# A change to a kernel

A Trainium2 kernel in raw Bass. Each change is traced through the code before it is run; then its result is given, and at the end why.

## The inputs

From the reference program:

~~~python
D_MODEL = 1024
BATCH = 1
SEQ = 256
DEPTH = 1
N_MEM = 256
EPS = 1e-6
NEG = -1e30
A_HEADS = 16
A_HEAD_DIM = 64
A_WIDTH = A_HEADS * A_HEAD_DIM
MOBA_BLOCK = 256
MOBA_TOPK = 3
MOBA_Q_CHUNK = 32
ROPE_THETA = 10000.0
B_HEADS = 8
B_KEY_DIM = 128
B_VAL_DIM = D_MODEL // B_HEADS
B_KEY_WIDTH = B_HEADS * B_KEY_DIM
B_VAL_WIDTH = B_HEADS * B_VAL_DIM
HGRN_CHUNK = 64
X_HEADS = 4
X_HEAD_DIM = D_MODEL // X_HEADS
FFN_HIDDEN = ((8 * D_MODEL + 3 * 256 - 1) // (3 * 256)) * 256
IN_WIDTHS = (A_WIDTH, A_WIDTH, A_WIDTH, B_KEY_WIDTH, B_KEY_WIDTH, B_VAL_WIDTH, B_VAL_WIDTH, D_MODEL, D_MODEL)
IN_WIDTH = A_WIDTH * 3 + B_KEY_WIDTH * 2 + B_VAL_WIDTH * 2 + D_MODEL * 2
DEPTH_2 = 2
CTX_LEN = 256
GRID_W = 64
N_MIXERS = 2
N_LAYERS_A = (DEPTH_2 + 1) // 2
N_LAYERS_B = DEPTH_2 // 2
BRANCH_WIDTH = D_MODEL
DA_HEAD_DIM = 64
DA_HEADS = BRANCH_WIDTH // (2 * DA_HEAD_DIM)
DA_QK_WIDTH = DA_HEADS * 2 * DA_HEAD_DIM
DA_IN_WIDTH = 2 * DA_QK_WIDTH + 2 * BRANCH_WIDTH
def setup_inputs(seed=0):
    out = dict(first_inputs(seed))
    for name, value in second_inputs(seed + 1).items():
        if name != "x":
            out[name + "_2"] = value
    return out
def setup_inputs(seed=0):
    import zlib
    import numpy as np
    out = dict(_drawn_inputs(seed))
    spreads = {}
    factors = {'norm_mix_g': 5.298,
     'hgrn_lb_logits': 2.695,
     'hgrn_norm_g': 7.691,
     'norm_x_g': 8.0,
     'norm_mem_g': 8.0,
     'norm_ffn_g': 3.948,
     'final_norm_g': 2.808,
     'ada_b_2': 2.678,
     'post_g_2': 2.721,
     'a_subln_g_2': 3.35,
     'b_qk_g_2': 8.0}
    for name, (base, spread) in spreads.items():
        noise = np.random.default_rng([zlib.crc32(name.encode()), seed]).standard_normal(out[name].shape)
        drawn = base * np.exp(spread * noise) if base else spread * noise
        out[name] = __import__('jax').numpy.asarray(drawn.astype(out[name].dtype))
    for name, factor in factors.items():
        out[name] = (out[name] * factor).astype(out[name].dtype)
    return out
~~~

## The kernel

This version passes the check below. Parts that the changes do not touch are left out, as marked.

~~~python
import math
from contextlib import ExitStack
import numpy as np
import concourse.bass as bass
from concourse import mybir
F32 = mybir.dt.float32
F32R = mybir.dt.float32r
I32 = mybir.dt.int32
U32 = mybir.dt.uint32
ALU = mybir.AluOpType
ACT = mybir.ActivationFunctionType
AX_X = mybir.AxisListType.X
P = 128
T = 256
D = 1024
DT = D // P
# ... lines 17 to 43 left out
RAW, HL, LOOK = 7, 4, 3
NLIN = 3
def program(nc, dram, out_dram):
    ctx = ExitStack()
    with ctx:
        base = 16512
        SLAB = DT * T * 4
# ... lines 51 to 61 left out
        at[0] += 14 * SLAB
        def slab(name, i, shape, dt=F32, extra=0):
            return place(name, [P] + shape, dt, slab0 + i * SLAB + extra)
        probs = place("probs", [P, 4, 512])
        probsT = place("probsT", [P, 2, 512])
        rot = place("rot", [P, 2, 512])
        rstd = place("rstd", [P, 2, 512])
        sqr = place("sqr", [P, 2, 512])
        ms = place("ms", [P, 40, 4])
        rt = ms
        mhalf = place("mhalf", [P, 1])
        ident = place("ident", [P, P])
        ones = place("ones", [P, P])
        causal = place("causal", [P, 2 * P])
        hmask_at = at[0]
        hmask = place("hmask", [P, LEVELS, P], U32)
        tab2 = place("tab2", [P, 4, T], F32, hmask_at)
        cs1 = place("cs1", [P, 2, T])
        cols = place("cols", [P, NCOLS])
        ada = place("ada", [P, 48, 2])
        stat = place("stat", [P, 4, 4, 2])
        lbt = place("lbt", [P, 4, 8])
        lamt = place("lamt", [P, 6])
        coef = place("coef", [P, 4, 8])
        assert at[0] <= 229368, at[0]
        xT = slab("xT", 0, [DT, T])
        XH, XL = slab("XH", 1, [DT, T], F32R), slab("XL", 2, [DT, T], F32R)
        Q, K = slab("Q", 3, [DT, T]), slab("K", 4, [DT, T])
        V = slab("V", 5, [2, D])
        qb, fb, og = slab("qb", 6, [DT, T]), slab("fb", 7, [DT, T]), slab("og", 9, [DT, T])
        ib = slab("ib", 8, [2, D])
        ga, gb = slab("ga", 10, [DT, T]), slab("gb", 11, [DT, T])
        AH, AL = slab("AH", 12, [DT, T], F32R), slab("AL", 13, [DT, T], F32R)
        memT = slab("memT", 0, [DT, T])
        MH, ML = slab("MH", 1, [DT, T], F32R), slab("ML", 2, [DT, T], F32R)
        kh = slab("kh", 3, [DT, T])
        decF, decB = slab("decF", 4, [4, T]), slab("decB", 4, [4, T], F32, SLAB // 2)
        qk = [slab("qk0", 5, [2, 4, T]), slab("qk1", 12, [2, 4, T])]
        KX, VX = slab("KX", 13, [DT, T]), slab("VX", 0, [2, D])
        HH, HLo = slab("HH", 7, [DT, T], F32R), slab("HLo", 8, [DT, T], F32R)
# ... lines 102 to 107 stand in the diff
        X2, XC = slab("X2", 0, [DT, T]), slab("XC", 1, [DT, T])
        WH, WL = slab("WH", 12, [2, DT, T], F32R), slab("WL", 3, [2, DT, T], F32R)
        silu_c = slab("silu_c", 2, [DT, 32])
        adaT = slab("adaT", 0, [512])
        wideT = [slab("wideT0", 2, [4, 512]), slab("wideT1", 5, [4, 512])]
        Q2, K2 = slab("Q2", 10, [DT, 2 * T]), slab("K2", 8, [DT, 2 * T])
        V2 = slab("V2", 6, [4, D])
        ZH, ZL = slab("ZH", 8, [DT, 2 * T], F32R), slab("ZL", 6, [DT, 2 * T], F32R)
        Y2 = slab("Y2", 12, [DT, 2 * T])
        QB = slab("QB", 8, [DT, T])
        KB = slab("KB", 9, [GQ_KV, 2 * T])
        VB = slab("VB", 9, [4, GQ_KV * GQ_HD], F32, SLAB // 2)
        BH, BL = slab("BH", 6, [DT, T], F32R), slab("BL", 7, [DT, T], F32R)
        YB, ZB = slab("YB", 12, [DT, T]), slab("ZB", 13, [DT, T])
        W3H, W3L = slab("W3H", 10, [2, DT, T], F32R), slab("W3L", 3, [2, DT, T], F32R)
        sqr2 = slab("sqr2", 5, [4, T])
        def psum(name):
            return ctx.enter_context(nc.psum_tensor(name, [P, 512], F32))
        lin = [psum(f"lin{i}") for i in range(NLIN)]
        sc_bank = [psum("score0"), psum("score1")]
        pt_bank, o_bank, sum_bank = psum("pt_bank"), psum("o_bank"), psum("sum_bank")
        ada_bank = [sc_bank[0], sc_bank[1], pt_bank]
        hg_banks = [(sc_bank[0], sc_bank[1]), (pt_bank, o_bank)]
        def sem(name):
            return ctx.enter_context(nc.semaphore(name))
        w_landed = [sem(f"w_landed{i}") for i in range(RAW)]
        w_hi_ready, w_lo_ready = sem("w_hi_ready"), sem("w_lo_ready")
        w_used = sem("w_used")
        c_in, c_ready = sem("c_in"), sem("c_ready")
        ada_used, ada_out, ada_turned, ada_ready = (sem(n) for n in ("ada_used", "ada_out", "ada_turned", "ada_ready"))
        lin_out = [sem(f"lin_out{i}") for i in range(NLIN)]
        cols_in = sem("cols_in")
        pool_const = sem("pool_const")
        const_in, x_in, mem_in, x_again, ctx_in, tab_in = (sem(n) for n in
                                                            ("const_in", "x_in", "mem_in", "x_again", "ctx_in", "tab_in"))
        tables = sem("tables")
        tables_act = sem("tables_act")
        tables_pe = sem("tables_pe")
        sq_ready, sq_used = sem("sq_ready"), sem("sq_used")
        sq2_ready, sq2_used = sem("sq2_ready"), sem("sq2_used")
        ms_ready, rt_ready = sem("ms_ready"), sem("rt_ready")
        bc_ready, rstd_ready = sem("bc_ready"), sem("rstd_ready")
        op_hi, op_ready = sem("op_hi"), sem("op_ready")
        u_ready = sem("u_ready")
        res_ready = sem("res_ready")
        half_done = sem("half_done")
        gate_in, silu_done = sem("gate_in"), sem("silu_done")
        hg_dec, hg_k = sem("hg_dec"), sem("hg_k")
        rot_ready, roped = sem("rot_ready"), sem("roped")
        scored, maxed, exped, probs_ready = (sem(n) for n in ("scored", "maxed", "exped", "probs_ready"))
        transposed, pt_ready, pv_done, heads_out = (sem(n) for n in ("transposed", "pt_ready", "pv_done", "heads_out"))
        gates_ready = sem("gates_ready")
        hg_qk, hg_scored, hg_taken, hg_att, hg_pv, hg_out = (sem(n) for n in
                                                             ("hg_qk", "hg_scored", "hg_taken", "hg_att", "hg_pv", "hg_out"))
        gate_used = sem("gate_used")
        silu_2 = sem("silu_2")
        dve_chain, act_chain = sem("dve_chain"), sem("act_chain")
        stored = sem("stored")
        def col(name, i=0):
            return cols[:, COLS[name][0] + i:COLS[name][0] + i + 1]
        def colr(name):
            a, n = COLS[name]
            return cols[:, a:a + n]
        steps = []
        tiles = []
        n_lin = [0]
        n_split = [0]
        n_z = [0]
        rot_uses = []
        stage_last = {}
        lin_of = {}
        pending = []
        defer = [False]
        def evac_pending():
            while pending:
                steps.append(("evac", pending.pop(0)))
        def lin_step(stage, t, kts, feat, op, width, evac, kind="split", part=None):
            pieces = []
            for tt in ([t] if feat else [t, t + 1]):
                k = 0
                while k < kts and part != 1:
                    n = min(DT, kts - k)
                    tile = {"stage": stage, "t": tt, "k": k, "n": n, "kind": kind, "i": len(tiles)}
                    tile["s"] = n_split[0]
                    n_split[0] += 1
                    tiles.append(tile)
                    pieces.append(tile)
                    k += n
            g = n_lin[0]
            n_lin[0] += 1
            stage_last[stage] = g
            slot = len(rot_uses)
            if evac[0] == "silu":
                rot_uses.append(("lin", g + 1))
                n_gate[0] += 1
            elif evac[0] == "zgate":
                n_z[0] += 1
                rot_uses.append(("z", n_z[0]))
            if part == 0:
                n_half[0] += 1
            pos = n_split[0]
            s = {"g": g, "pieces": pieces, "feat": feat, "op": op, "w": width, "evac": evac, "part": part,
                 "t": t, "stage": stage, "pos": pos, "kind": kind, "kts": kts, "half": n_half[0],
                 "slot": slot, "z": n_z[0], "gate": n_gate[0], "first_slot": None if feat or kind != "split" else (pos - 2) % HL}
            assert feat or (pos % 2 == 0)
            if evac[0] == "qk3":
                s["sq"] = new_sq(evac[3], 0, None, width // P, 1)
                lin_sq[0] = s["sq"]
            s["later"] = defer[0]
            steps.append(("lin", s))
            lin_of[stage, t] = g
            if defer[0]:
                pending.append(s)
        def together(stage, ts):
            members = [s for kind, s in steps if kind == "lin" and (s["stage"], s["t"]) in [(stage, t) for t in ts]]
            members = members[-len(ts):]
            for s in members:
                s["members"] = members
        def operand(H, L, wide=False, ops=None):
            return {"H": H, "L": L, "wide": wide, "ops": ops}
        def new_norm(n_in, W, bank=None):
            n = n_norm[0]
            n_norm[0] += 1
            return {"n": n, "inv": 1.0 / n_in, "w": W, "bank": bank or sum_bank, "own": bank is not None}
        def new_sq(N, k, src, tts, K):
            count = n_sq2 if N["own"] else n_sq
            m = count[0]
            count[0] += 1
            N["m"] = count[0]
            return {"N": N, "k": k, "src": src, "tts": tts, "K": K, "m": m}
        def own_sq(N, k, src, after):
            s = new_sq(N, k, src, N["w"] // P, DT)
            s["after"] = after
            steps.append(("sqa", s))
            own_late.append(s)
            assert len(own_late) <= 4
        def own_sums():
            while own_late:
                steps.append(("sqmm", own_late.pop(0)))
        def sq_step(N, k, src, K=DT, after=None, kind="sq"):
            s = new_sq(N, k, src, N["w"] // P, K)
            s["after"] = after
            s["pos"] = n_split[0]
            if kind == "sq":
                steps.append(("sq", s))
                return
            if k:
                steps.append(("sqmm", N["late"]))
            N["late"] = s
            steps.append(("sqa", s))
# ... lines 258 to 269 left out
        def gain_step(k, src, gain, H, L, after=None):
            n_op[0] += 1
            n_hi[0] += 1
            steps.append(("gain", {"k": k, "src": src, "gain": gain, "H": H, "L": L, "after": after, "op": n_op[0],
                                   "hi": n_hi[0], "pos": n_split[0]}))
        def shift_step(N, layer, st, src, H, L, pos=None):
            first = n_op[0]
            n_op[0] += DT
            n_hi[0] += DT
            for k in range(0, DT, 2):
                steps.append(("shift", {"N": N, "layer": layer, "st": st, "src": src, "H": H, "L": L, "op0": first,
# ... lines 281 to 295 left out
        def rope_step(dst, halves, cos, sin, after_g=None, after_res=None):
            steps.append(("rope", {"r": n_rope[0], "dst": dst, "half": halves, "cos": cos, "sin": sin,
                                   "after_g": after_g, "after_res": after_res, "slot": len(rot_uses)}))
# ... lines 299 to 301 left out
        def ada_some(k):
            for _ in range(k):
# ... lines 304 to 308 left out
                for half in range(2):
                    n = 2 * DT * g + 2 * kt + half
                    tile = {"stage": "ada", "t": n, "k": 0, "n": DT, "kind": "ada", "i": len(tiles), "a": n}
# ... lines 312 to 318 left out
        def attention(new_units, fill, fill_first=False):
            todo = []
            for cb in new_units:
                cb["c"] = len(combos)
                combos.append(cb)
                for u in cb["units"]:
                    u["u"] = len(units)
                    u["c"] = cb["c"]
                    u["bank"] = sc_bank[u["u"] % 2]
# ... lines 328 to 368 left out
        def feat8(stage, op, evac, width=T, kts=DT, fill=None):
            for t in range(8):
                lin_step(stage, t, kts, True, op, width, evac)
# ... lines 372 to 396 left out
        def head_a(h):
# ... lines 398 to 404 left out
            return {"units": [u], "blocks": [(0, 0), (128, 128), (256, 256)], "out": (r, 64),
                    "copies": [(slice(0, 384), probsT, slice(0, 384))],
                    "pv": [(0, 256, vh[0], (0, 256), True, False), (128, 128, vh[1], (256, 128), False, True)],
                    "first": h % 2 == 0, "last": h % 2 == 1,
# ... lines 409 to 412 left out
        def fill_w():
            for _ in range(3):
                if todo:
                    n, t, ev, feat = todo.pop(0)
                    lin_step(n, t, DT, feat, XW, T, ev)
# ... lines 418 to 449 left out
        for i in range(2 * ROUNDS):
# ... lines 451 to 454 left out
            if kv:
                n, t, ev, feat = kv.pop(0)
                lin_step(n, t, DT, feat, MW, T, ev)
# ... lines 458 to 480 left out
        def residual(stage, op, kts, gain, H, L, beside=None, ada_each=0):
            N = new_norm(D, T)
            ops = []
            for t in range(8):
                ada_some(ada_each)
                lin_step(stage, t, kts, True, op, T, ("add", hres))
                if t == 0 and beside:
                    beside()
                sq_step(N, t, hres[:, t, :], DT, ("g", lin_of[stage, t]), "late")
                if gain:
                    gain_step(t, hres[:, t, :], gain, H[:, t, :], L[:, t, :], ("g", n_lin[0] - 1))
                    ops.append(n_op[0])
            return N, operand(H, L, ops=ops) if gain else None
        def first_two(N, first, second):
            defer[0] = True
            first()
# ... lines 497 to 501 left out
        N3, op3 = residual("w_out", operand(GH, GL), DT, "norm_x", NH, NL)
# ... lines 503 to 509 left out
        def head_x(h):
# ... lines 511 to 518 left out
            return {"units": [u], "blocks": [(0, 0), (128, 256), (256, 128), (384, 384)], "out": (0, 128), "pv": pv,
                    "copies": [(slice(0, 512), probsT, slice(0, 512))], "first": True, "last": True,
# ... lines 521 to 527 left out
        N4, op4 = residual("wo_x", operand(CH, CL), DT, "norm_ffn", NH, NL)
        steps.append(("silu_c", {}))
        NP = [new_norm(D, T), new_norm(D, T)]
        for t in range(FT):
# ... lines 532 to 537 left out
            def gate():
                lin_step("gate", t, DT, True, op4, T, ("silu", None, N4))
            def up():
                lin_step("up", t, DT, True, op4, T, ("up", None, N4))
            if t == 0:
                first_two(N4, gate, up)
            else:
                gate()
                up()
# ... lines 547 to 571 left out
        def wide_2(stage, t, dst):
            lin_step(stage, t, DT, True, W2, 2 * T, ("act", dst))
# ... lines 574 to 586 left out
        def head_da(h):
            made = []
            vh = [V2[:, i, h * 128:h * 128 + 128] for i in range(4)]
            for part in range(3):
# ... lines 591 to 613 left out
                made.append({"units": us, "blocks": blocks, "out": (0, 128), "pv": pv, "copies": copies, "head": h,
                             "first": True, "last": True, "evac": ("copy", Q2[:, h, :], 512), "need_v": h // 2 * 2})
# ... lines 616 to 664 left out
        def gate_half(st, t):
            half = slice(st * T, (st + 1) * T)
            n_z[0] += 1
            rot_uses.append(("z", n_z[0]))
            steps.append(("zgate", {"t": t, "z": n_z[0], "slot": len(rot_uses) - 1, "g": lin_of["z_2", t], "w": T,
                                    "silu": n_z[0], "raw": K2[:, :, half], "O": Q2[:, :, half], "H": ZH[:, :, half],
                                    "L": ZL[:, :, half]}))
# ... lines 672 to 719 left out
        for t, N in enumerate(q_norms):
            N["bank"], N["col"] = pt_bank, 4 * t
# ... lines 722 to 756 left out
        def head_gq(h):
            kv_ = h // (GQ_HEADS // GQ_KV)
            made = []
            for part in range(2):
# ... lines 761 to 767 left out
                made.append({"units": [u], "blocks": [(kt * 128, kt * 128) for kt in range(4)], "out": (0, 128),
                             "pv": pv, "copies": [(slice(0, 512), wideT[h % 2][:, :, part * 128:part * 128 + 128], None)],
                             "head": h, "first": True, "last": True, "evac": ("copy", QB[:, h, :], T)})
# ... lines 771 to 773 left out
        def gate_3(t):
            n_z[0] += 1
            rot_uses.append(("z", n_z[0]))
            steps.append(("zgate", {"t": t, "z": n_z[0], "slot": len(rot_uses) - 1, "g": lin_of["z_3", t], "w": T,
                                    "silu": n_z[0], "raw": ZB, "O": QB, "H": BH, "L": BL, "heads": heads_gq + t + 1}))
# ... lines 779 to 822 left out
        w_out_pos = max(s["pos"] for k, s in steps if k == "lin" and s["stage"] == "w_out")
        def after_lin(eng, g):
            for b in range(NLIN):
                uses = len(range(b, g + 1, NLIN))
                if uses:
                    eng.wait_ge(lin_out[b], uses)
        def lin_done(eng, s):
            if s["part"] == 0:
                eng.wait_ge(half_done, s["half"])
            else:
                eng.wait_ge(w_used, s["pos"])
        def source_ready(eng, after, first):
# ... lines 835 to 842 left out
            elif after[0] == "g":
                after_lin(eng, after[1])
# ... lines 845 to 859 left out
        def rot_free(eng, slot):
            if slot >= 2:
                kind, n = rot_uses[slot - 2]
# ... lines 863 to 870 left out
        def _(sp):
            sp.dma_start(cols[:, :], dram["cols"]).then_inc(cols_in, 16)
            sp.dma_start(xT[:, :, :], dram["xT"]).then_inc(x_in, 16)
            for name, dst in (("positions", rot[:, 0, 0:T].bitcast(I32)), ("ident", ident[:, :]),
                              ("ones", ones[:, :]), ("causal", causal[:, :]), ("hmask", hmask[:, :, :])):
                sp.dma_start(dst, dram[name]).then_inc(const_in, 16)
            def load(tile):
# ... lines 878 to 886 left out
                sp.dma_start(raw[:, i % RAW, 0:n], dram[tile["stage"]][tile["t"], :, tile["k"] * P:tile["k"] * P + n])\
# ... lines 888 to 895 left out
        def _(pe):
# ... lines 897 to 911 left out
            def begin(s):
                begun.append(s["g"])
                products(s, range(DT // 2))
            def products(s, ks):
                g = s["g"]
                bank = lin[g % NLIN]
                if g >= NLIN:
                    pe.wait_ge(lin_out[g % NLIN], g // NLIN)
                if s["stage"] in ("br_attn", "wo_x"):
                    pe.wait_ge(heads_out, s["groups"])
                if s["stage"] == "w_out":
                    after_lin(pe, stage_last["br_hgrn"])
                if s["stage"] == "ffn_out":
                    after_lin(pe, stage_last["up"])
                op, W = s["op"], s["w"]
                H, L, wide = op["H"], op["L"], op["wide"]
                new = op["ops"] is not None and op not in seen_op
                if new:
                    seen_op.append(op)
                two_streams = len(H.shape) == 4
                def moving(X, k):
                    return (X[:, :, k, :] if wide else X[:, 0, k, :]) if two_streams else X[:, k, :]
                def tokens(X, k, tt):
                    if two_streams:
                        return X[:, tt // 2, k, tt % 2 * P:(tt % 2 + 1) * P]
                    return X[:, k, tt * P:(tt + 1) * P]
                for tile in s["pieces"]:
                    pe.wait_ge(w_hi_ready, tile["s"] + 1)
                    pe.wait_ge(w_lo_ready, tile["s"] + 1)
                    slot = tile["s"] % HL
                    if not s["feat"]:
                        continue
                    for k in range(tile["n"]) if ks is None else ks:
                        wh = w_hi[:, slot, k * P:(k + 1) * P]
                        wl = w_lo[:, slot, k * P:(k + 1) * P]
                        kk = tile["k"] + k
                        first, final = kk == 0, kk == s["kts"] - 1
                        if new:
# ... lines 950 to 957 stand in the diff
                if s["feat"]:
                    return
                slot = s["first_slot"]
                tts = range(2) if s["part"] is None else range(2 * s["part"], 2 * s["part"] + 2)
                for tt in tts:
                    o = bank[:, tt % 2 * 2 * P:(tt % 2 + 1) * 2 * P]
                    for k in range(DT):
                        wh = w_hi[:, slot:slot + 2, k * P:(k + 1) * P]
                        wl = w_lo[:, slot:slot + 2, k * P:(k + 1) * P]
                        xh, xl = tokens(H, k, tt), tokens(L, k, tt)
                        nc.tensor.matmul(o, xh, wh, start=(k == 0), stop=False)
                        nc.tensor.matmul(o, xh, wl, start=False, stop=False)
                        last = nc.tensor.matmul(o, xl, wh, start=False, stop=(k == DT - 1))
                if s["part"] == 0:
                    last.then_inc(half_done, 1)
                else:
                    last.then_inc(w_used, 2)
            def side_by_side(members):
                first = members[0]
                op, W = first["op"], first["w"]
                H, L, wide = op["H"], op["L"], op["wide"]
                if op["ops"] is not None:
                    seen_op.append(op)
                for s in members:
                    if s["g"] >= NLIN:
                        pe.wait_ge(lin_out[s["g"] % NLIN], s["g"] // NLIN)
                    pe.wait_ge(w_hi_ready, s["pieces"][0]["s"] + 1)
                    pe.wait_ge(w_lo_ready, s["pieces"][0]["s"] + 1)
                def moving(X, k):
                    if len(X.shape) == 4:
                        return X[:, :, k, :] if wide else X[:, 0, k, :]
                    return X[:, k, :]
                for k in range(DT):
                    if op["ops"] is not None:
                        pe.wait_ge(op_ready, op["ops"][k])
                    if "gates" in first:
                        pe.wait_ge(gate_used, first["gates"] + k + 1)
                    for s in members:
                        slot = s["pieces"][0]["s"] % HL
                        bank = lin[s["g"] % NLIN]
                        wh = w_hi[:, slot, k * P:(k + 1) * P]
                        wl = w_lo[:, slot, k * P:(k + 1) * P]
                        nc.tensor.matmul(bank[:, 0:W], wh, moving(H, k), start=k == 0, stop=False)
                        nc.tensor.matmul(bank[:, 0:W], wh, moving(L, k), start=False, stop=False)
                        last = nc.tensor.matmul(bank[:, 0:W], wl, moving(H, k), start=False, stop=k == DT - 1)
# ... lines 1003 to 1024 left out
            def sq(s):
                own, bank = s["N"]["own"], s["N"]["bank"]
# ... lines 1027 to 1038 left out
                for tt in range(s["tts"]):
                    src = sqr2[:, s["m"] % 4, tt * P:(tt + 1) * P] if own else sqr[:, s["m"] % 2, tt * P:(tt + 1) * P]
                    last = nc.tensor.matmul(bank[:, c0 + 2 * tt:c0 + 2 * tt + 2], src, ones[:, 0:2], start=(s["k"] == 0 and tt == 0),
                                            stop=(s["k"] == s["K"] - 1 and tt == s["tts"] - 1))
                last.then_inc(sq2_used if own else sq_used, 1)
            def bc(s):
# ... lines 1045 to 1050 left out
                for tt in range(s["tts"]):
                    last = nc.tensor.matmul(s["N"]["bank"][:, tt * P:(tt + 1) * P],
# ... lines 1053 to 1055 left out
            def score(u):
# ... lines 1057 to 1069 left out
                if "need_q" in u:
                    after_lin(pe, lin_of["q_x", u["need_q"]])
                elif "need_g" in u:
                    after_lin(pe, u["need_g"])
                for c0, w, q_, k_, st, sp_ in u["mm"]:
                    last = nc.tensor.matmul(u["bank"][:, c0:c0 + w], q_, k_, start=st, stop=sp_)
# ... lines 1076 to 1085 left out
            def values(cb):
                pe.wait_ge(pt_ready, cb["c"] + 1)
                if "need_v" in cb:
                    after_lin(pe, lin_of["v_2", cb["need_v"]])
                if cb["first"] and cb["g0"]:
                    pe.wait_ge(heads_out, cb["g0"])
                r0, m = cb["out"]
                for c0, w, v_, b, st, sp_ in cb["pv"]:
                    moving = probsT[:, cb["c"] % 2, b[0]:b[0] + b[1]] if isinstance(b, tuple) else b
                    last = nc.tensor.matmul(o_bank[r0:r0 + m, c0:c0 + w], v_, moving, start=st, stop=sp_)
# ... lines 1096 to 1121 left out
            def hvalues(s):
                grp = s["grp"]
                after_lin(pe, stage_last["g_b"])
# ... lines 1125 to 1177 left out
        def _(act):
            chained = [0]
            split_done = [0]
            scal = nc.scalar
            def chain(ins):
                chained[0] += 1
                ins.then_inc(act_chain, 1)
                act.wait_ge(act_chain, chained[0])
            def split(upto, stream):
                for i in range(split_done[0], min(upto, len(splits))):
# ... lines 1188 to 1194 left out
                    scal.copy(w_hi[:, i % HL, 0:n], raw[:, tile["i"] % RAW, 0:n]).then_inc(w_hi_ready, 1)
                    split_done[0] = i + 1
            def setup(s):
                act.wait_ge(tables, 1)
                scal.activation(cs1[:, :, :], cs1[:, :, :], ACT.Sin).then_inc(tables_act, 1)
                act.wait_ge(tables_pe, 1)
                scal.activation(lamt[:, 2:4], sum_bank[:, 0:2], ACT.Exp).then_inc(tables_act, 1)
                act.wait_ge(tables, 4)
                scal.activation(lbt[:, 1:3, :], lbt[:, 1:3, :], ACT.Exp).then_inc(tables_act, 1)
            def silu_c_(s):
                act.wait_ge(c_in, 16)
                scal.activation(silu_c[:, :, :], silu_c[:, :, :], ACT.Silu).then_inc(c_ready, 1)
            def adaout(s):
                act.wait_ge(ada_used, 2 * DT * (s["g"] + 1))
                if s["g"]:
                    act.wait_ge(ada_turned, s["g"])
                scal.copy(adaT[:, :], ada_bank[s["g"]][:, :]).then_inc(ada_out, 1)
            def silu(s):
                if s["evac"][0] == "silu":
                    after_lin(act, s["g"])
                    r = rot[:, s["slot"] % 2, 0:s["w"]]
                    scal.activation(r, r, ACT.Silu).then_inc(silu_done, 1)
            def square(s, src, W):
                m = s["m"]
                if s["N"]["own"]:
                    if m >= 4:
                        act.wait_ge(sq2_used, m - 3)
                    scal.activation(sqr2[:, m % 4, 0:W], src, ACT.Square).then_inc(sq2_ready, 1)
                    return
                if m >= 2:
                    act.wait_ge(sq_used, m - 1)
                dst = sqr[:, m % 2, 0:W]
                if len(src.shape) == 3:
                    dst = dst.rearrange("p (h t) -> p h t", h=src.shape[1])
                scal.activation(dst, src, ACT.Square).then_inc(sq_ready, 1)
            def sq(s):
                source_ready(act, s["after"], s["k"] == 0)
                square(s, s["src"], s["N"]["w"])
            def linear(s):
                g, ev, t, W = s["g"], s["evac"], s["t"], s["w"]
                bank = lin[g % NLIN]
                free = lin_out[g % NLIN]
                if ev[0] == "act":
                    lin_done(act, s)
                    scal.copy(ev[1][:, t, 0:W], bank[:, 0:W]).then_inc(free, 1)
                elif ev[0] == "tok":
                    lin_done(act, s)
                    cs = slice(t * P, (t + 2) * P)
                    if ev[3] is None:
                        a = 0 if s["part"] is None else 2 * s["part"]
                        scal.copy(ev[1][:, a:a + 2, cs], bank[:, :].rearrange("p (t n) -> p t n", t=2)).then_inc(free, 1)
                    else:
                        n = ev[3]["n"]
                        act.wait_ge(rt_ready, ev[3]["rti"] + 1)
                        for tt in range(2):
                            ins = scal.activation(ev[1][:, tt, cs], bank[:, tt * 2 * P:(tt + 1) * 2 * P], ACT.Copy,
                                                  scale=rt[:, n, tt:tt + 1])
                        ins.then_inc(free, 1)
                elif ev[0] == "silu" and not s["later"]:
                    silu(s)
                elif ev[0] == "zgate":
                    lin_done(act, s)
                    rot_free(act, s["slot"])
                    scal.activation(rot[:, s["slot"] % 2, 0:W], bank[:, 0:W], ACT.Silu).then_inc(free, 1)
                elif ev[0] == "qk3":
                    lin_done(act, s)
                    square(s["sq"], bank[:, 0:W], W)
                    scal.activation(ev[1][:, t, 0:W], bank[:, 0:W], ACT.Copy, scale=col(*ev[2])).then_inc(free, 1)
            def zgate(s):
                after_lin(act, s["g"])
                rot_free(act, s["slot"])
                if "heads" in s:
                    scal.activation(rot[:, s["slot"] % 2, 0:s["w"]], s["raw"][:, s["t"], :], ACT.Tanh, scale=0.5).then_inc(silu_2, 1)
                else:
                    scal.activation(rot[:, s["slot"] % 2, 0:s["w"]], s["raw"][:, s["t"], :], ACT.Silu).then_inc(silu_2, 1)
            def gates_(s):
                after_lin(act, s["g"])
                for a in s["silu"]:
                    scal.activation(a[:, :, :], a[:, :, :], ACT.Silu).then_inc(gates_ready, 1)
                for a in s["sig"]:
                    scal.activation(a[:, :, :], a[:, :, :], ACT.Sigmoid).then_inc(gates_ready, 1)
            def gain(s):
# ... lines 1277 to 1280 left out
                scal.activation(s["H"], s["src"], ACT.Copy, scale=col(s["gain"], s["k"])).then_inc(op_hi, 1)
            def shift(s):
                if s["pos"]:
                    act.wait_ge(w_used, s["pos"])
                for k in range(s["k0"], s["k0"] + 2):
                    act.wait_ge(u_ready, s["u0"] + k + 1)
                    scal.activation(s["H"][:, s["st"], k, :], probs[:, k % 2, 0:T], ACT.Identity,
                                    bias=ada[:, 24 * s["layer"] + k, s["st"]:s["st"] + 1]).then_inc(op_hi, 1)
            def rope(s):
                if s["after_g"] is not None:
                    after_lin(act, s["after_g"])
                if s["after_res"]:
                    act.wait_ge(res_ready, s["after_res"])
                r, hf = s["slot"], s["half"]
                rot_free(act, r)
                for p0 in range(0, P, 2 * hf):
                    scal.mul(rot[p0:p0 + hf, r % 2, 0:T], s["dst"][p0 + hf:p0 + 2 * hf, :], -1.0)
                    ins = scal.copy(rot[p0 + hf:p0 + 2 * hf, r % 2, 0:T], s["dst"][p0:p0 + hf, :])
                ins.then_inc(rot_ready, 1)
            def score(u):
# ... lines 1301 to 1304 left out
                for j, (c0, w, mask) in enumerate(u["segs"]):
                    dst = probs[:, i % 4, c0:c0 + w]
                    ins = scal.activation(dst, dst if mask is not None else u["bank"][:, c0:c0 + w], ACT.Exp,
# ... lines 1308 to 1311 left out
            def transp(cb):
# ... lines 1313 to 1315 left out
                for src, dst, cs in cb["copies"]:
# ... lines 1317 to 1321 left out
                    scal.copy(dst, src).then_inc(pt_ready, 1)
            def hvalues(s):
                for j in range(2):
                    act.wait_ge(hg_pv, 2 * s["grp"] + j + 1)
                    a = 4 * s["grp"] + 2 * j
                    scal.copy(qb[:, a:a + 2, :], sc_bank[j][:, :].rearrange("p (h t) -> p h t", h=2))\
# ... lines 1328 to 1347 left out
        def _(dve):
# ... lines 1349 to 1351 left out
            def chain(ins):
                chained[0] += 1
                ins.then_inc(dve_chain, 1)
                dve.wait_ge(dve_chain, chained[0])
# ... lines 1356 to 1368 left out
            def setup(s):
                dve.wait_ge(const_in, 80)
                vec.tensor_scalar(lamt[:, 5:6], col("subln"), 1.0 - LAM_INIT, None, ALU.mult)
                chain(vec.tensor_copy(cs1[:, 0, :], rot[:, 0, 0:T].bitcast(I32)))
                chain(vec.tensor_scalar(rot[:, 1, 0:T], cs1[:, 0, :], col("invfreq"), None, ALU.mult))
                for j, shift in ((0, 0.25), (1, 0.0)):
                    ang, turns, dst = rot[:, 1, 0:T], rot[:, 1, T:2 * T], cs1[:, j, :]
# ... lines 1376 to 1380 left out
                    if j == 0:
                        chain(vec.tensor_scalar(dst, dst, math.pi / 2, None, ALU.add))
                    chain(vec.tensor_scalar(dst, dst, PI_F, -PI_F, ALU.min, ALU.max)) if j == 0 else \
                        vec.tensor_scalar(dst, dst, PI_F, -PI_F, ALU.min, ALU.max).then_inc(tables, 1)
                lam0 = COLS["lam"][0]
                lp = cols[0:64, lam0:lam0 + 4].rearrange("p (a b) -> p a b", b=2)
                vec.tensor_tensor(lamt[0:64, 0:2], lp[:, :, 0], lp[:, :, 1], ALU.mult).then_inc(tables, 1)
                l0 = cols[:, COLS["lb"][0]:COLS["lb"][0] + 8]
                l1 = cols[:, COLS["lb"][0] + 8:COLS["lb"][0] + 16]
                chain(vec.tensor_tensor(lbt[:, 0, :], l0, l1, ALU.max))
                vec.tensor_sub(lbt[:, 1, :], l0, lbt[:, 0, :]).then_inc(tables, 1)
                vec.tensor_sub(lbt[:, 2, :], l1, lbt[:, 0, :]).then_inc(tables, 1)
                dve.wait_ge(tables_act, 3)
                chain(vec.tensor_add(lbt[:, 0, :], lbt[:, 1, :], lbt[:, 2, :]))
                chain(vec.reciprocal(lbt[:, 0, :], lbt[:, 0, :]))
                chain(vec.tensor_mul(lbt[:, 0, :], lbt[:, 0, :], lbt[:, 1, :]))
                chain(vec.tensor_scalar(lbt[:, 3, :], lbt[:, 0, :], -1.0, 1.0, ALU.mult, ALU.add))
                chain(vec.tensor_sub(lamt[:, 4:5], lamt[:, 3:4], lamt[:, 2:3]))
                vec.tensor_scalar(lamt[:, 4:5], lamt[:, 4:5], -LAM_INIT, None, ALU.add).then_inc(tables, 1)
            def two_parts(H, L, src):
                chain(vec.tensor_copy(H, src))
                return vec.tensor_sub(L, src, H.bitcast(F32))
            def r_of(N, w):
                dve.wait_ge(rstd_ready, N["r"] + 1)
                return rstd[:, N["r"] % 2, 0:w]
            def linear(s):
                if not s["later"]:
                    evacuate(s)
            def evacuate(s):
                if "bc" in s:
                    bc(s["bc"])
                g, ev, t, W = s["g"], s["evac"], s["t"], s["w"]
                bank = lin[g % NLIN]
                free = lin_out[g % NLIN]
                if ev[0] in ("act", "tok", "qk3"):
                    return
                lin_done(dve, s)
                if ev[0] == "R":
# ... lines 1419 to 1430 stand in the diff
                    after_lin(dve, g)
                    r = rot[:, s["slot"] % 2, 0:W]
                    chain(vec.tensor_mul(r, r, O_[:, t, 0:W]))
                    two_parts(H[:, t, :], L[:, t, :], r).then_inc(gate_used, 1)
                elif ev[0] == "gate_a":
                    dve.wait_ge(gates_ready, 5)
                    vec.tensor_mul(ga[:, t, :], ga[:, t, :], bank[:, 0:W]).then_inc(free, 1)
                elif ev[0] == "gate_b":
                    chain(vec.tensor_mul(gb[:, t, :], gb[:, t, :], bank[:, 0:W]))
                    chain(vec.tensor_add(gb[:, t, :], gb[:, t, :], ga[:, t, :]))
                    two_parts(GH[:, t, :], GL[:, t, :], gb[:, t, :]).then_inc(free, 1)
                elif ev[0] == "add":
                    dve.wait_ge(x_again, 16)
                    vec.tensor_add(ev[1][:, t, :], ev[1][:, t, :], bank[:, 0:W]).then_inc(free, 1)
            def zgate(s):
                dve.wait_ge(silu_2, s["silu"])
                t, r = s["t"], rot[:, s["slot"] % 2, 0:s["w"]]
                if "heads" in s:
                    dve.wait_ge(heads_out, s["heads"])
                    chain(vec.scalar_tensor_tensor(r, r, 1.0, s["raw"][:, t, :], ALU.add, ALU.mult))
                    chain(vec.scalar_tensor_tensor(r, r, 0.5, s["O"][:, t, :], ALU.mult, ALU.mult))
                else:
                    chain(vec.tensor_mul(r, r, s["O"][:, t, :]))
                two_parts(s["H"][:, t, :], s["L"][:, t, :], r).then_inc(gate_used, 1)
            def rt_(s):
                w = s["tts"]
                dve.wait_ge(sq2_used if s["N"]["own"] else sq_used, s["N"]["m"])
                if "many" in s:
                    q = s["many"]
                    sums = s["N"]["bank"][:, 0:2 * w * q].rearrange("p (q t two) -> p q t two", t=w, two=2)[:, :, :, 0]
                    vec.tensor_scalar(ms[:, s["n"]:s["n"] + q, 0:w], sums, s["N"]["inv"], EPS, ALU.mult, ALU.add)\
                        .then_inc(ms_ready, 1)
                    return
                sums = s["N"]["bank"][:, 0:2 * w].rearrange("p (t two) -> p t two", two=2)[:, :, 0]
                vec.tensor_scalar(ms[:, s["n"], 0:w], sums, s["N"]["inv"], EPS, ALU.mult, ALU.add).then_inc(ms_ready, 1)
            def bc(s):
                N = s["N"]
                dve.wait_ge(bc_ready, s["r"] + 1)
                vec.tensor_copy(rstd[:, s["r"] % 2, 0:s["w"]], N["bank"][:, 0:s["w"]]).then_inc(rstd_ready, 1)
# ... lines 1470 to 1475 left out
            def gain(s):
                dve.wait_ge(op_hi, s["hi"])
                vec.scalar_tensor_tensor(s["L"], s["src"], col(s["gain"], s["k"]), s["H"].bitcast(F32), ALU.mult,
                                         ALU.subtract).then_inc(op_ready, 1)
            def shift(s):
                r = r_of(s["N"], T)
# ... lines 1482 to 1492 left out
                for k in range(k0, k0 + (3 if k0 == DT - 2 else 2)):
# ... lines 1494 to 1498 left out
                    if k:
                        j = k - 1
                        dve.wait_ge(op_hi, s["hi0"] + k)
                        vec.scalar_tensor_tensor(s["L"][:, st, j, :], probs[:, j % 2, 0:T], ada[:, j0 + j, st:st + 1],
                                                 s["H"][:, st, j, :].bitcast(F32), ALU.add, ALU.subtract)\
# ... lines 1504 to 1512 left out
            def post(s):
                k, st = s["k"], s["st"]
                r = r_of(s["N"], T)
                if k == 0:
                    after_lin(dve, s["g"])
# ... lines 1518 to 1526 left out
            def final(s):
                k = s["k"]
                if k == 0:
                    after_lin(dve, stage_last["ffn_out"])
                vec.scalar_tensor_tensor(X2[:, k, :], hres[:, k, :], col("final", k), r_of(s["N"], T), ALU.mult,
                                         ALU.mult).then_inc(res_ready, 1)
            def headn(s):
                w = s["N"]["w"]
                r = r_of(s["N"], w)
                if s["gain"] is None:
                    after_lin(dve, s["g"])
# ... lines 1538 to 1543 left out
            def hgate(s):
                pr = s["pr"]
                r = r_of(s["N"], 512)
# ... lines 1547 to 1552 left out
                two = slice(2 * pr, 2 * pr + 2)
                chain(vec.tensor_mul(qb[:, two, :], qb[:, two, :], og[:, two, :]))
                two_parts(HH[:, two, :], HLo[:, two, :], qb[:, two, :]).then_inc(op_ready, 1)
            def rope(s):
                r = rot[:, s["slot"] % 2, 0:T]
# ... lines 1558 to 1563 left out
            def score(u):
# ... lines 1565 to 1568 left out
                for j, (c0, w, mask) in enumerate(u["segs"]):
                    src = u["bank"][:, c0:c0 + w]
# ... lines 1571 to 1606 left out
            def values(cb):
# ... lines 1608 to 1610 left out
                ev = cb["evac"]
                if ev[0] == "split":
                    for H, L, cs in ev[1]:
                        ins = vec.tensor_copy(H, o_bank[:, cs])
                    chain(ins)
                    for H, L, cs in ev[1]:
                        ins = vec.tensor_sub(L, o_bank[:, cs], H.bitcast(F32))
                    ins.then_inc(heads_out, 1)
                else:
                    vec.tensor_copy(ev[1], o_bank[:, 0:ev[2]]).then_inc(heads_out, 1)
            def hprep(s):
                dve.wait_ge(gates_ready, 3)
# ... lines 1623 to 1627 left out
            def hform(s):
# ... lines 1629 to 1632 left out
                if i == 1:
                    after_lin(dve, g_br_attn)
# ... lines 1635 to 1725 left out
def kernel(**inputs):
# ... lines 1727 to 1730 left out
    vec = np.zeros((P, NCOLS), np.float32)
# ... lines 1732 to 1756 left out
    cut(a["w_ffn_in"][0], ("gate", "up"), [FFN] * 2)
# ... lines 1758 to 1775 left out
~~~

## The check

Each version is built for the chip and then run in the instruction-level simulator with its race detector on. The run must end, and the outputs must be finite and agree with the reference within bounds. A version can fail by a data race, a semaphore race, a deadlock, NaN or inf, wrong values, a read of memory that it has not written, or a refusal by the build. The simulator fills memory that was never written with NaN and refuses most reads of bytes that still belong to an earlier tile.

## Change 1, to the kernel above

~~~diff
--- before.py
+++ after.py
@@ -102,6 +102,7 @@
         GH, GL = slab("GH", 1, [DT, T], F32R), slab("GL", 2, [DT, T], F32R)
         hres = slab("hres", 3, [DT, T])
         NH, NL = slab("NH", 5, [DT, T], F32R), slab("NL", 6, [DT, T], F32R)
+        NHL = slab("NHL", 5, [2, DT, T], F32R)
         QX = slab("QX", 7, [DT, T])
         CH, CL = slab("CH", 8, [DT, T], F32R), slab("CL", 9, [DT, T], F32R)
         FH, FL = slab("FH", 7, [FT, T], F32R), slab("FL", 10, [FT, T], F32R)
@@ -950,8 +951,12 @@
                             pe.wait_ge(op_ready, op["ops"][kk])
                         if "gates" in s:
                             pe.wait_ge(gate_used, s["gates"] + kk + 1)
-                        nc.tensor.matmul(bank[:, 0:W], wh, moving(H, kk), start=first, stop=False)
-                        nc.tensor.matmul(bank[:, 0:W], wh, moving(L, kk), start=False, stop=False)
+                        if s["stage"] in ("gate", "up"):
+                            nc.tensor.matmul(bank[:, :].rearrange("p (two n) -> p two n", two=2), wh, NHL[:, :, kk, :],
+                                             start=first, stop=False)
+                        else:
+                            nc.tensor.matmul(bank[:, 0:W], wh, moving(H, kk), start=first, stop=False)
+                            nc.tensor.matmul(bank[:, 0:W], wh, moving(L, kk), start=False, stop=False)
                         last = nc.tensor.matmul(bank[:, 0:W], wl, moving(H, kk), start=False, stop=final)
                     if ks is None or ks[-1] == DT - 1:
                         last.then_inc(w_used, 1)
@@ -1419,12 +1424,18 @@
                     vec.tensor_mul(ev[1][:, t, :], bank[:, 0:W], r_of(ev[2], W)).then_inc(free, 1)
                 elif ev[0] == "silu":
                     rot_free(dve, s["slot"])
-                    vec.tensor_mul(rot[:, s["slot"] % 2, 0:W], bank[:, 0:W], r_of(ev[2], W)).then_inc(free, 1)
+                    r = rot[:, s["slot"] % 2, 0:W]
+                    chain(vec.tensor_copy(r, bank[:, W:2 * W]))
+                    chain(vec.tensor_add(r, r, bank[:, 0:W]))
+                    vec.tensor_mul(r, r, r_of(ev[2], W)).then_inc(free, 1)
                 elif ev[0] == "up":
+                    u = rot[:, s["slot"] % 2, 0:W]
+                    chain(vec.tensor_copy(u, bank[:, W:2 * W]))
+                    chain(vec.tensor_add(u, u, bank[:, 0:W]))
                     dve.wait_ge(silu_done, s["gate"])
                     r = rot[:, (s["slot"] - 1) % 2, 0:W]
                     chain(vec.tensor_mul(r, r, r_of(ev[2], W)))
-                    chain(vec.tensor_mul(r, r, bank[:, 0:W]))
+                    chain(vec.tensor_mul(r, r, u))
                     two_parts(FH[:, t, :], FL[:, t, :], r).then_inc(free, 1)
                 elif ev[0] == "zgate":
                     O_, H, L = ev[1:]
~~~

### Trace

1. The hunks in order.
- Hunk 1 adds the name `NHL`, `slab("NHL", 5, [2, DT, T], F32R)`, over slabs 5 and 6.
- Hunk 2 changes `products` on PE. For stages `gate` and `up`, the two products `wh·H` and `wh·L` become one matmul over `NHL[:, :, kk, :]`, writing all 512 columns of `lin[g % 3]`. `wl·H` still goes to columns 0:256.
- Hunk 3a, DVE `silu`: copies the upper half of the bank into `rot[slot % 2]`, adds the lower half, then multiplies by rstd. Two `dve_chain` increments are added.
- Hunk 3b, DVE `up`: uses `rot[slot % 2]` as scratch `u`, then multiplies the other half `r` by rstd and by `u`. Two more chain increments are added.

2. Does `NHL` cover exactly `NH` and `NL`? `SLAB = DT * T * 4` = 8192 bytes, and `place` receives `slab0 + i * SLAB`. `NH` starts at slab0+40960 and `NL` at slab0+49152. `NHL` has 2·8·256 fp32 elements, or 16384 bytes, starting at slab0+40960. `NHL[:, 0, kk, :]` is at offset kk·1024, which is `NH[:, kk, :]`. `NHL[:, 1, kk, :]` is at 8192+kk·1024, which is `NL[:, kk, :]`. At kk=0, 3 and 7 the offsets are 0/8192, 3072/11264 and 7168/15360, so they match. No space is added.

3. Who writes those bytes before the first read? `residual("wo_x", ..., "norm_ffn", NH, NL)` emits `gain_step` for t = 0..7. ACT writes `s["H"]` through an F32R view and increments `op_hi`. DVE waits for `op_hi`, writes `s["L"]`, also F32R, and increments `op_ready`. PE waits `op_ready` for `op["ops"][kk]` while the operand is new. That wait stands before the changed matmul and covers both halves, because the L write follows the wait on H. The bytes are written under the names `NH` and `NL`, in the same dtype and at the same addresses. Later `gate` and `up` steps skip the wait, but PE has already passed all eight. `FH` (22 tiles of 1 KiB from slab 7, ending at slab 9.75) and `FL` (from slab 10) do not touch slabs 5 and 6.

4. Is the wide matmul legal? The moving operand is [128, 2, 256] with element steps 2048 and 1: 512 columns in fp32r. The output is `bank[:, :]` viewed as [128, 2, 256], 512 fp32 = 2 KiB, one bank. The Trainium skill on PSUM allows an output of at most one bank and 512 columns. The stationary `wh` is 128 by 128, unchanged. The partition dimension stays first in both views.

5. Are the accumulation bits right? At kk=0, `start=first` clears the bank's bits and writes all 512 columns. `wl·H` at kk=0 has `start=False` and columns 0:256 have their bits set, so it adds. At kk=3 both matmuls add; at kk=7 both add. The lower half ends as Σ(wh·H + wl·H) and the upper half as Σ wh·L. `begin` covers kk 0..3 and a later call the rest; `first` depends only on `kk == 0`, so the split does not restart the bank.

6. The upper half never receives a matmul with `stop=True`. Is reading it a fault? The Trainium skill's PSUM page says `last_mm` has no observable effect in hardware and behaves as 0x0. PE `sq` has the same form: stop is set only for `tt == s["tts"] - 1`, so columns 0:2 of a two-part norm never see stop, yet `rt_` reads them. That read is part of the version that passes, so the simulator accepts the form. This closes.

7. Could some `gate` or `up` go through `side_by_side`, which writes only 0:W? Then DVE would add stale upper columns. `together(stage, ts)` gathers members of a single stage. In the FFN loop each pass makes one `gate` and one `up` with the same t. For t=0, `first_two(N4, gate, up)` defers one of each; its later lines are left out. `begin(s)` calls `products(s, range(DT // 2))`. No printed line groups gate with up, though this path is not fully visible.

8. Operands of the new DVE instructions. `tensor_copy(r, bank[:, W:2*W])` has one PSUM input. `tensor_add(r, r, bank[:, 0:W])` has one SBUF and one PSUM input. `tensor_mul(r, r, r_of(...))` has two SBUF inputs, both from partition 0. The rule of one PSUM tensor input is kept. `W` = 256, so `W:2*W` is 256:512.

9. Read-after-write on DVE. In `silu`, copy is chained, add is chained, and the multiply increments `free` = `lin_out`. ACT `silu` uses `after_lin(act, s["g"])`, so it sees the last multiply. In `up`, copy and add are chained, then the r multiply, then `r·u`, all chained, then `two_parts`. Each dependent pair has its own wait. The helper counts its own increments, so the four extra ones keep the targets right.

10. Does `u` hit a live half of `rot`? A gate takes slot n = `len(rot_uses)` and appends. Its up takes slot n+1 and appends nothing. Thus r is n % 2 and u is (n+1) % 2.
- With n=10: gate in half 0, u in half 1. The next gate has n=11, half 1; its up has r in half 1 and u in half 0.
- Gate 11 overwrites half 1 on DVE after up 10 finished `r·u`, which is chained.
- Up 11 writes u to half 0, the r of up 10. ACT's Silu on that half ended before up 10 passed `silu_done`.
- The last pair follows the same alternation.

11. Up 10's last `tensor_sub` reads its r and is not chained. Can up 11's copy overwrite it too soon? Gate 11 lies between, with two chained DVE instructions and waits on their completion. The Trainium skill states the VectorE queue is strict FIFO, and that a following op does not start until the pipe empties unless it is not held; FIFO alone is issue order. Here the subtraction stands ahead of two chained instructions whose completions DVE waited for, on a single in-order datapath, so its read is over before u is written.

12. At t=0, who last used the half taken by `u`? Earlier slots were rope uses, written by ACT and consumed by DVE before this point in DVE's order. Gate 0 and up 0 are both deferred, and `pending.pop(0)` evacuates gate first. ACT's deferred Silu touches only r, and `up` waits `silu_done` before reading it.

13. Bank reuse. In `silu` the last bank read is the chained add, before `lin_out` rises. In `up` both bank reads are chained before `free` rises at the end. PE waits `lin_out[g % NLIN]` ≥ `g // NLIN` before the next start, so the wider write cannot collide with these reads. The `silu` bank is held longer, but neither new DVE chain waits on a later PE step, so no cycle forms.

14. Values. `silu` forms (upper + lower)·rstd; `up` forms silu·rstd·(upper + lower). Both equal the former sums apart from rounding order.

15. No fault is found. The riskiest access is scratch `u` in `rot[slot % 2]` without `rot_free`; it is closed by `silu_done` in the previous up and by gate's chained instructions between. What remains is the unseen part of `first_two` and the half whose group never gets a stop. The forecast is a pass.

Verdict before the run: it passes the check (chance of passing: 82 in 100).

### Result

The version read memory that it had not written, or went out of bounds.

~~~text
RuntimeError: Attempt to read data for sbuf tensor NHL_102 (id: 59) accessed memory that's potentially conflicting with
  - NH_100 (line 57, 
~~~

## Trying a fix

Step 3 already meets this fault: it notes that the bytes are written under the names `NH` and `NL` and wrongly takes equal addresses as enough. The message refuses a read through `NHL_102` (id 59) because `NH_100` holds the bytes; it is cut after "line 57". Writer and reader need one tensor.

~~~diff
--- before.py
+++ after.py
@@ -102,6 +102,6 @@
         GH, GL = slab("GH", 1, [DT, T], F32R), slab("GL", 2, [DT, T], F32R)
         hres = slab("hres", 3, [DT, T])
-        NH, NL = slab("NH", 5, [DT, T], F32R), slab("NL", 6, [DT, T], F32R)
         NHL = slab("NHL", 5, [2, DT, T], F32R)
+        NH, NL = NHL[:, 0, :, :], NHL[:, 1, :, :]
         QX = slab("QX", 7, [DT, T])
         CH, CL = slab("CH", 8, [DT, T], F32R), slab("CL", 9, [DT, T], F32R)
~~~

`gain_step` now writes both halves through views of `NHL`, so the wide matmul reads the tensor that was written, at unchanged addresses and in an unchanged dtype. Slicing a view again is already done with `ZH[:, :, half]`, and the views keep three dimensions. No space or semaphore count changes. The risks are a left-out line that needs a tensor rather than a view, a `first_two` path that skips the upper half, and the scratch `u`. Chance of passing: 80 in 100.

The patched version passed the check.

The patched version passed, so the new ownership and the wide matmul over both halves hold in the simulator; it was not run on a chip. Only the names changed: addresses, dtype, waits and arithmetic are those of the failing version, so the patch only quiets the check. It gives up no part of the change. The forecast's worries over a left-out line, the `first_two` path and the scratch `u` brought no failure.

## Why change 1 failed

The rule that decides is the check's own: most reads of bytes that still belong to an earlier tile are refused, and this matmul's read is one of them. Before the change, `moving(H, kk)` and `moving(L, kk)` read through the same tensors that `gain_step` wrote. There was no data hazard to cure, since the wait on `op_ready` precedes the read. A chip has no tensor names, and the code gives identical addresses and dtype, so this read would return the intended data there; not run on a chip.

The trace in hindsight. Step 3 went wrong when it closed on address, dtype and wait order, although the check refuses most reads of bytes that belong to another tile. The printed code showed three separate `slab` calls and no write through `NHL`, which was enough to foresee the refusal. Step 2's arithmetic is right but answers only where the bytes lie.

Step 6 holds, and its two grounds cover different things. The parallel with `sq` shows that the simulator accepts the form; the Trainium skill's PSUM page, on `last_mm`, covers the chip.

Step 11 does not rest on issue order alone. It joins the order of the VectorE queue and datapath with the completions of the two chained instructions issued after the subtraction. Step 15 ranked the `rot` scratch as the riskiest access, when the new name was; the patched version passed with that scratch as the change wrote it.

To carry over. When a change adds a second tensor over bytes written through other tensors, check that at each read the bytes it reads were last written through the new name, or that all names are views of one tensor. Equal addresses and correct waits do not satisfy this simulator's ownership check.
